# A change to a kernel

A Trainium2 kernel in raw Bass. Each change is traced through the code before it is run; then its result is given, and at the end why.

## The inputs

From the reference program:

~~~python
D_MODEL = 1024
BATCH = 1
SEQ = 512
DEPTH = 2
DEC_BATCH = 1
DEC_SEQ = 64
PAST_LEN = 256
CHUNK = 64
N_MEM = 256
HEAD_DIM = 64
SB_HEADS = 8
SB_WIDTH = SB_HEADS * HEAD_DIM
CONV_WIDTH = 256
CONV_K = 3
HG_HEADS = 4
HG_WIDTH = HG_HEADS * HEAD_DIM
MIX_WIDTH = SB_WIDTH + CONV_WIDTH + HG_WIDTH
MEM_HEADS = 4
MEM_HEAD_DIM = D_MODEL // MEM_HEADS
D_FF = 2816
Q_BLOCK = 128
N_SUBLAYERS = 4
EPS = 1e-6
F_FLOOR = 1e-30
IN_SPLITS = (SB_WIDTH,) * 3 + (CONV_WIDTH,) * 3 + (HG_WIDTH,) * 4
IN_WIDTH = sum(IN_SPLITS)
IN_OFFSETS = tuple(int(o) for o in np.cumsum(IN_SPLITS)[:-1])
kernel_name = "hybrid_stream_sb_conv_hgrn2_step"
_drawn_inputs = setup_inputs
def setup_inputs(seed: int = 0) -> dict:
    key = jax.random.key(seed)
    ks = jax.random.split(key, 32)
    f32 = jnp.float32
    def nrm(k, shape, scale=1.0):
        return jax.random.normal(k, shape, f32) * scale
    def wt(k, shape, fan_in):
        return jax.random.normal(k, shape, f32) * fan_in ** -0.5
    def gain(k, shape):
        return 1.0 + 0.01 * jax.random.normal(k, shape, f32)
    return {
        "x_prompt": nrm(ks[0], (BATCH, SEQ, D_MODEL)),
        "x_sample": nrm(ks[1], (DEC_BATCH, DEC_SEQ, D_MODEL)),
        "mem_prompt": nrm(ks[2], (BATCH, N_MEM, D_MODEL)),
        "cache_sb_k": nrm(ks[3], (DEPTH, DEC_BATCH, PAST_LEN, SB_HEADS, HEAD_DIM)),
        "cache_sb_v": nrm(ks[4], (DEPTH, DEC_BATCH, PAST_LEN, SB_HEADS, HEAD_DIM)),
        "cache_mem_k": nrm(ks[5], (DEPTH, DEC_BATCH, N_MEM, MEM_HEADS, MEM_HEAD_DIM)),
        "cache_mem_v": nrm(ks[6], (DEPTH, DEC_BATCH, N_MEM, MEM_HEADS, MEM_HEAD_DIM)),
        "state_conv": nrm(ks[7], (DEPTH, DEC_BATCH, CONV_K - 1, CONV_WIDTH)),
        "state_hgrn": nrm(ks[8], (DEPTH, DEC_BATCH, HG_HEADS, HEAD_DIM, HEAD_DIM), 0.5),
        "norm_pre": gain(ks[9], (DEPTH, N_SUBLAYERS, D_MODEL)),
        "norm_post": gain(ks[10], (DEPTH, N_SUBLAYERS, D_MODEL)),
        "ffn1_gu": wt(ks[11], (DEPTH, D_MODEL, 2 * D_FF), D_MODEL),
        "ffn1_down": wt(ks[12], (DEPTH, D_FF, D_MODEL), D_FF),
        "w_in": wt(ks[13], (DEPTH, D_MODEL, IN_WIDTH), D_MODEL),
        "conv_w": wt(ks[14], (DEPTH, CONV_K, CONV_WIDTH), CONV_K),
        "hg_lb": nrm(ks[15], (DEPTH, HG_WIDTH), 0.1),
        "hg_norm": gain(ks[16], (DEPTH, HG_WIDTH)),
        "w_out": wt(ks[17], (DEPTH, MIX_WIDTH, D_MODEL), MIX_WIDTH),
        "mem_norm": gain(ks[18], (DEPTH, D_MODEL)),
        "w_mk": wt(ks[19], (DEPTH, D_MODEL, D_MODEL), D_MODEL),
        "w_mv": wt(ks[20], (DEPTH, D_MODEL, D_MODEL), D_MODEL),
        "w_mq": wt(ks[21], (DEPTH, D_MODEL, D_MODEL), D_MODEL),
        "w_mo": wt(ks[22], (DEPTH, D_MODEL, D_MODEL), D_MODEL),
        "ffn2_gu": wt(ks[23], (DEPTH, D_MODEL, 2 * D_FF), D_MODEL),
        "ffn2_down": wt(ks[24], (DEPTH, D_FF, D_MODEL), D_FF),
    }
def setup_inputs(seed=0):
    import zlib
    import numpy as np
    out = dict(_drawn_inputs(seed))
    spreads = {}
    factors = {'norm_post': 3.597, 'hg_norm': 8.0, 'mem_norm': 4.87, 'cache_sb_k': 3.784}
    for name, (base, spread) in spreads.items():
        noise = np.random.default_rng([zlib.crc32(name.encode()), seed]).standard_normal(out[name].shape)
        drawn = base * np.exp(spread * noise) if base else spread * noise
        out[name] = __import__('jax').numpy.asarray(drawn.astype(out[name].dtype))
    for name, factor in factors.items():
        out[name] = (out[name] * factor).astype(out[name].dtype)
    return out
~~~

## The kernel

This version passes the check below. Parts that the changes do not touch are left out, as marked.

~~~python
from contextlib import ExitStack
import concourse.bass as bass
from concourse import mybir
F32 = mybir.dt.float32
F32R = mybir.dt.float32r
BF16 = mybir.dt.bfloat16
U8 = mybir.dt.uint8
ALU = mybir.AluOpType
ACT = mybir.ActivationFunctionType
AX = mybir.AxisListType
P = 128
D = 1024
DEPTH = 2
KD = D // P
SEQ, DEC, PAST, NMEM = 512, 64, 256, 256
T = SEQ + DEC
HT = T // 2
FF = 2816
# ... lines 19 to 21 left out
NCH = SEQ // P
EPS = 1e-6
# ... lines 24 to 36 left out
TILES = {"F1": 2 * KF, "D1": KD, "IN": NIN, "OUT": KD, "MK": 0, "MVQ": KD, "MO": KD, "F2": 2 * KF, "D2": KD}
NT = sum(TILES.values())
# ... lines 39 to 56 left out
LATE = [("C", 0, U_HEAD, 4, 0), ("C", 1, U_HEAD, 5, 1), ("K", 0, U_HEAD, 6, 2), ("V", 0, U_HEAD, 7, 3),
# ... lines 58 to 73 left out
def tile_base(l, phase):
    names = [p[0] for p in PHASES]
    return l * NT + sum(TILES[n] for n in names[:names.index(phase)])
# ... lines 77 to 83 left out
HALF = [slice(0, HT), slice(HT, T)]
# ... lines 85 to 88 left out
def hybrid_trunk(nc, i, o):
    ctx = ExitStack()
    with ctx:
# ... lines 92 to 99 left out
        G = H + 2 * KD * T
# ... lines 101 to 136 left out
        xtok = place("xtok", [P, NCH + 1, D], F32, G)
# ... lines 138 to 144 left out
        M = W + 6 * KU * P
        sq = place("sq", [P, 2, T], F32, M)
        sqp = place("sqp", [P, 4, HT], F32, M)
        sq7 = place("sq7", [P, T], F32, M + 3 * T)
# ... lines 149 to 154 left out
        sacc_s = place("sacc_s", [P, 4 * DEC], F32, M + 4 * T + 2 * P)
        acc = place("acc", [P, T], F32, M + 5 * T)
        rinv = place("rinv", [P, T], F32, M + 6 * T)
        k_rows = [place("k_rows0", [P, 2, 512], F32, g + 9216), place("k_rows2", [P, 2, 512], F32, M), place("k_rows4", [P, 512], F32, M + 5 * T)]
        pr = place("pr", [P, NCH + 1, NMEM], F32, M)
        pT = [place("pT0", [P, 2, T], F32, G + 4608 + 6 * T), place("pT1", [P, 2, T], F32, M + (NCH + 1) * NMEM)]
# ... lines 161 to 164 left out
        small = place("small", [P, 80], F32, m0 + 1064)
        identb = place("identb", [P, P], BF16, m0 + 1144)
        negb = place("negb", [P, P], BF16, m0 + 1208)
        ident, ntri, nones, ones, bones = (cst[:, n, :] for n in range(5))
        eps = small[:, 0:1]
        lbv = small[:, 1:5]
        oml = small[:, 5:9]
# ... lines 172 to 177 stand in the diff
        rrec = small[:, 65:73]
        past = small[:, 73:77]
        PS = ctx.enter_context(nc.psum_tensor("PS", [P, 8, 512], F32))
        BK = [PS[:, n, :] for n in range(8)]
        PX = [PS[:, 2 * n:2 * n + 2, :] for n in range(2)]
        YT = [PS[:, 4 * n:4 * n + 2, :] for n in range(2)]
        PL = [PS[:, 4 + 2 * n:6 + 2 * n, :] for n in range(2)]
        PW = [PS[:, 2 + 3 * n:5 + 3 * n, :] for n in range(2)]
        def sem(name):
            return ctx.enter_context(nc.semaphore(name))
# ... lines 188 to 192 left out
        unit_d = sem("unit_products_done")
        tile_e = sem("psum_tile_emptied")
        mkv_e = sem("memory_tile_emptied")
        psq_r, acc_r, sq7_r, pms_r, pye_r = (sem(n) for n in (
            "post_square_ready", "post_squares_added", "last_tile_squared", "post_mean_square", "post_root_estimated"))
        qsq_r, qsq_d, qye_r, rs_r = (sem(n) for n in ("pre_square_ready", "pre_square_summed", "pre_root_estimated", "pre_root_ready"))
        six_d = sem("seventh_tile_half_done")
        qadd_r = sem("second_half_squares_added")
        half_d, half_e = sem("last_tile_half_done"), sem("last_tile_half_emptied")
        x_r, hi_r, lo_r = sem("x_ready"), sem("h_hi_ready"), sem("h_lo_ready")
        y_r = sem("y_scaled")
# ... lines 204 to 228 left out
            sem(n) for n in ("mem_loaded", "mem_squares", "mem_root", "mem_normed", "mem_transposed", "m_hi_ready", "m_lo_ready"))
        ck_l, cv_l, side_d, bank3_e, kr_s = (
            sem(n) for n in ("cache_k_loaded", "cache_v_loaded", "side_transposes_done", "bank_3_emptied", "mem_k_stored"))
# ... lines 232 to 238 stand in the diff
        gpre = lambda l, n, k: par[:, (l * 4 + n) * 8 + k:(l * 4 + n) * 8 + k + 1]
        gpost = lambda l, n, k: par[:, 64 + (l * 4 + n) * 8 + k:64 + (l * 4 + n) * 8 + k + 1]
        gmem = lambda l, k: par[:, 128 + l * 8 + k:129 + l * 8 + k]
# ... lines 242 to 247 left out
        def part(ap, n, second):
            w = 1 << n
            c0 = w // 2 * second
            if n < LEVELS:
                return ap[:, :, :].rearrange("p c (n w) -> p (c n) w", w=w)[:, :, c0:c0 + w // 2]
            return ap[:, :, 0:SEQ].rearrange("p c (n w) -> p c n w", w=w)[:, :, :, c0:c0 + w // 2]
        flat = lambda pair: pair.rearrange("p b t -> p (b t)")
        halves = lambda ap: ap.rearrange("p (h t) -> p h t", h=2)
        POST = {"D1": 0, "OUT": 1, "MO": 2, "D2": 3}
# ... lines 257 to 262 stand in the diff
            def view(w):
                return w.rearrange("(k p) m -> p k m", p=P)
            sp.dma_start(cst[:, :, :], i["cf"].rearrange("n p m -> p n m")).then_inc(id_l, 16)
            for c in range(4):
                cols = slice(c * 256, (c + 1) * 256)
                sp.dma_start(xtok[:, 0:NCH, cols], i["x_prompt"][0].rearrange("(b p) d -> p b d", p=P)[:, :, cols]).then_inc(xin_l[c], 16)
                sp.dma_start(xtok[0:DEC, NCH, cols], i["x_sample"][0][:, cols]).then_inc(xin_l[c], 16)
            def load(u, kt, src):
                if u >= NW:
                    sp.wait_ge(unit_d, u - NW + 1)
                sp.dma_start(raw[:, u % NW, 0:kt * P].rearrange("p (k m) -> p k m", k=kt), src).then_inc(w_l[u % NW], 16)
            def ffn_weights(l, pu, pd, gu, dn):
                v, a = view(gu[l]), unit_base(l, pu)
                for n in range(2 * KF):
                    c0 = n % 2 * FF + n // 2 * P
                    load(a + n, KD, v[:, :, c0:c0 + P])
                v, a = view(dn[l]), unit_base(l, pd)
                for n in range(2 * KD):
                    load(a + n, KU, v[:, n % 2 * KU:(n % 2 + 1) * KU, n // 2 * P:(n // 2 + 1) * P])
            def columns(w, l, a, tiles):
                v = view(i[w][l])
                for n, m in enumerate(tiles):
                    load(a + n, KD, v[:, :, m * P:(m + 1) * P])
            for l in range(DEPTH):
                ffn_weights(l, "F1", "D1", i["ffn1_gu"], i["ffn1_down"])
                columns("w_in", l, unit_base(l, "IN"), [*range(NIN - NHG, NIN), *range(12, 18), *range(12)])
                columns("w_out", l, unit_base(l, "OUT"), range(KD))
                columns("w_mk", l, unit_base(l, "MK"), range(KD))
                for m in range(KD):
                    columns("w_mv", l, unit_base(l, "MVQ") + 2 * m, [m])
# ... lines 293 to 298 stand in the diff
            def products(kt, out, lhs, rhs, first, last):
                n = 0
                for k in range(kt):
                    for a, b in ((0, 0), (0, 1), (1, 0)):
                        m = mm(out, lhs(a, k), rhs(b, k), start=(first and n == 0), stop=(last and n == 3 * kt - 1))
                        n += 1
                return m
            wt = lambda s: (lambda part, k: (whi, wlo)[part](s, slice(k * P, (k + 1) * P)))
            def pieces(ws, slot, h, k, hi, lo, k0, first, last, gate=None):
                for n, (a, b) in enumerate(((0, 0), (1, 0), (0, 1))):
# ... lines 309 to 312 left out
                    m = mm(PL[slot][:, h, 0:HT], wt(ws)(a, k), (hi, lo)[b][:, k0 + k, HALF[h]],
                           start=(first and n == 0), stop=(last and n == 2))
                return m
            def unit(u, slot, ws, hi, lo, kt=KD, k0=0, first=True, last=True, middle=None, order=None):
# ... lines 317 to 326 left out
                m.then_inc(unit_d, 1)
            def wide_unit(u, slot, ws, two, kt=KD, k0=0, first=True, last=True, middle=None):
                pe.wait_ge(wlo_r, u + 1)
                for k in range(kt):
# ... lines 331 to 334 left out
                    for j, (c0, c1) in enumerate(WIDE):
                        mm(PW[slot][:, j, 0:c1 - c0], wt(ws)(0, k), row[:, c0:c1], start=begin, stop=end and j == 2, skip_group_check=True)
                    for j in range(2):
                        m = mm(PW[slot][:, j, 0:HT], wt(ws)(1, k), row[:, HALF[j]], start=False, stop=end, skip_group_check=True)
                m.then_inc(unit_d, 1)
            def post_begin(pn, h):
                pe.wait_ge(acc_r, added_before(pn + 1) - (1 if pn % 4 == 2 and h == 0 else 0))
                mm(PX[1][:, h, 0:HT], ones, acc[:, HALF[h]], start=True, stop=False, skip_group_check=True)
            def post_sum(pn, h):
                pe.wait_ge(sq7_r, 2 * pn + h + 1)
                mm(PX[1][:, h, 0:HT], ones, sq7[:, HALF[h]], start=False, stop=True, skip_group_check=True).then_inc(pms_r, 1)
            def pre_sum(pn, h, k):
                if pn and h == 0 and k == 0:
                    pe.wait_ge(rs_r, 2 * pn)
                pe.wait_ge(qsq_r, upto(pn, h, k))
                mm(PX[0][:, h, 0:HT], ones, sqp[:, piece(pn, h, k) % 4, :], start=(k == 0), stop=(k == KD - 1)).then_inc(qsq_d, 1)
            def pre_sum_second(pn):
                pe.wait_ge(qadd_r, pn)
                mm(PX[0][:, 1, 0:HT], ones, second_home(pn)[:, 0, :], start=True, stop=True).then_inc(qsq_d, 1)
            def close(pn, units, hi, lo, kt):
                for h in range(2):
                    for s, (u, k0) in enumerate(units):
                        if h == 0:
                            pe.wait_ge(wlo_r, u + 1)
                        for k in range(kt):
# ... lines 360 to 366 stand in the diff
                    if h == 0:
                        m.then_inc(half_d, 1)
            def close_two(pn, a, t, hi, lo):
                for h in range(2):
                    for s in range(2):
# ... lines 372 to 375 left out
                        for k in range(KD):
                            m = pieces(u % NW, s, h, k, hi, lo, 0, k == 0, k == KD - 1)
                            if h == 1 and s == 0 and k == 0:
                                post_begin(pn, 0)
                                post_sum(pn, 0)
                        m.then_inc(unit_d if h else (six_d, half_d)[s], 1)
            def opening(pn, a, t):
                pe.wait_ge(wlo_r, a + 1)
                if pn == 0:
                    for k in range(KD):
                        for h in range(2):
                            m = pieces(a % NW, 0, h, k, h_hi, h_lo, 0, k == 0, k == KD - 1, gate=upto(pn, h, k))
                        if k == KD - 1:
                            m.then_inc(unit_d, 1)
# ... lines 390 to 396 left out
                    m.then_inc(unit_d, 1)
                    return
                pe.wait_ge(tile_e, t - 1)
                for h in range(2):
                    for k in range(KD):
                        m = pieces(a % NW, 0, h, k, h_hi, h_lo, 0, k == 0, k == KD - 1, gate=upto(pn, h, k))
                        if h == 1 and k == KD - 1:
                            m.then_inc(unit_d, 1)
# ... lines 405 to 410 left out
                    if h == 0:
                        pe.wait_ge(half_e, pn)
# ... lines 413 to 417 left out
                    if h == 1:
                        m.then_inc(unit_d, 1)
# ... lines 420 to 444 left out
            for k in range(KD):
                pe.wait_ge(xin_l[k // 2], 32)
                if k >= 2:
                    pe.wait_ge(x_r, 2 * (k - 1))
# ... lines 449 to 455 left out
            for l in range(DEPTH):
# ... lines 457 to 480 left out
                def level(n):
# ... lines 482 to 487 left out
                    for c in range(NXA if n < LEVELS else NCH):
                        nt, c0 = rows(c), c * P
# ... lines 490 to 504 left out
                def chunk(c):
                    nt, c0 = rows(c), c * P
# ... lines 507 to 536 left out
                def late(j):
                    kind, n, _, _, bank = LATE[j]
# ... lines 539 to 555 left out
                def scores(n):
# ... lines 557 to 561 left out
                    if kind == "S":
                        for u in range(2):
                            z = BK[2 * (n % 2) + u]
                            for e in (0, 64):
                                own = proj[e:e + 64, Q0 + 2 * q + u, SEQ:T]
                                mm(z[e:e + 64, 0:PAST], own, kpast[e:e + 64, 2 * q + u, :], start=True, stop=True, skip_group_check=True)
                                mm(z[e:e + 64, PAST:PAST + DEC], own, proj[e:e + 64, K0 + 2 * q + u, SEQ:T], start=False, stop=True,
                                   skip_group_check=True)
# ... lines 570 to 719 left out
                def side(kind, n):
                    bank3_free((kind, n))
                    for q in range(2):
                        for b in range(2):
                            if kind == "C":
                                src = mtok[:, b, (2 * n + q) * P:(2 * n + q + 1) * P]
                            elif kind == "K":
                                src = mk_p[:, 4 * (n % 2) + 2 * q + b, n // 2 * P:(n // 2 + 1) * P]
                            else:
                                src = mvT[:, 2 * q + b, n % 2 * P:(n % 2 + 1) * P]
                            m = nc.tensor.transpose(BK[3][:, (2 * q + b) * P:(2 * q + b + 1) * P], src, ident)
                    m.then_inc(side_d, 1)
                def x_scores(h):
                    pe.wait_ge(tile_e, t + 2 * h + 2)
                    if h == 0:
                        pe.wait_ge(rs_r, 2 * (pn + 1))
# ... lines 736 to 745 left out
                def x_turn(h):
                    pe.wait_ge(pn_r, NXA * (MH * l + h + 1))
# ... lines 748 to 770 left out
                for kind, m in X_ORDER:
# ... lines 772 to 778 left out
                    if m == 0:
                        pe.wait_ge(x_r, upto(pn, 1, 0))
# ... lines 781 to 788 left out
                    beside = {2 + 4 * n: lambda job=job: side(*job) for n, job in enumerate(X_SIDE.get(m, []))}
# ... lines 790 to 797 left out
                a, t = unit_base(l, "MO"), tile_base(l, "MO")
                pe.wait_ge(xalo_r, 8 * (l + 1) - 1)
                for m in range(KD - 2):
                    if m >= 2:
                        pe.wait_ge(tile_e, t + m - 1)
# ... lines 803 to 818 stand in the diff
            chain = [0]
            def link(ins):
                chain[0] += 1
                ins.then_inc(ach, 1)
                act.wait_ge(ach, chain[0])
            def split(c, words, turn=0):
                act.wait_ge(w_l[c % NW], turn * 32 + 16 * (c // NW + 1))
                A(whi(c % NW, slice(0, words)), rawu(c % NW, slice(0, words)), ACT.Copy).then_inc(whi_r, 1)
            def upcoming(u):
                if u < NU:
                    split(u, unit_words(u))
            def keep_part(to, slot):
                A(to, flat(PS[:, 3 + 3 * slot:5 + 3 * slot, :])[:, HT:HT + T], ACT.Copy).then_inc(part_r, 1)
            def pre_piece(pn, h, k):
                l, n, j = pn // 4, pn % 4, piece(pn, h, k)
                act.wait_ge(x_r, 2 * (k + 1) if pn == 0 else upto(pn, h, k))
                A(h_hi[:, k, HALF[h]], x[:, k, HALF[h]], ACT.Copy, scale=gpre(l, n, k)).then_inc(hi_r, 1)
                if pn and h:
                    A(second_home(pn)[:, k, :], x[:, k, HALF[h]], ACT.Square).then_inc(qsq_r, 1)
# ... lines 838 to 840 left out
                A(sqp[:, j % 4, :], x[:, k, HALF[h]], ACT.Square).then_inc(qsq_r, 1)
            def pre_root(pn, h):
                act.wait_ge(qsq_d, summed_before(pn) + KD + h if pn else upto(pn, h, KD - 1))
                link(A(rinv[:, HALF[h]], PX[0][:, h, 0:HT], ACT.Ln, scale=1.0 / D, bias=eps))
                A(rinv[:, HALF[h]], rinv[:, HALF[h]], ACT.Exp, scale=-0.5).then_inc(qye_r, 1)
            def post_square(pn, m):
                if m == 0:
                    to = acc[:, :]
                else:
                    if m >= 3:
                        act.wait_ge(acc_r, added_before(pn) + m - 2)
                    to = sq[:, m % 2, :]
                if pn % 4 in (0, 3):
                    A(to, y[:, m, :], ACT.Square).then_inc(psq_r, 1)
                else:
                    A(halves(to), PL[m % 2][:, :, 0:HT], ACT.Square).then_inc(psq_r, 1)
            def seventh_square(pn, h):
                act.wait_ge(acc_r, added_before(pn) + KD - 4)
                A(sq[:, 0, HALF[h]], PL[0][:, h, 0:HT], ACT.Square).then_inc(psq_r, 1)
            def last_square(pn, h):
                A(sq7[:, HALF[h]], PL[1][:, h, 0:HT], ACT.Square).then_inc(sq7_r, 1)
            def post_root(pn, h):
                act.wait_ge(pms_r, 2 * pn + h + 1)
                link(A(rinv[:, HALF[h]], PX[1][:, h, 0:HT], ACT.Ln, scale=1.0 / D, bias=eps))
                A(rinv[:, HALF[h]], rinv[:, HALF[h]], ACT.Exp, scale=-0.5).then_inc(pye_r, 1)
            def close(pn, t, e, beside):
                act.wait_ge(half_d, pn + 1)
                last_square(pn, 0)
                act.wait_ge(tile_e, t)
                post_root(pn, 0)
                if -1 in beside:
                    beside[-1]()
                for j in range(2 * KD):
                    if pn < 4 * DEPTH - 1:
                        pre_piece(pn + 1, j // KD, j % KD)
                    if j in beside:
                        beside[j]()
                if KD + KD in beside:
                    beside[KD + KD]()
            def raw_tile(to, a, slot):
                act.wait_ge(unit_d, a + 1)
                A(halves(to), PL[slot][:, :, 0:HT], ACT.Copy).then_inc(tile_e, 1)
            def square_b(pn, e):
                act.wait_ge(unit_d, e)
                last_square(pn, 1)
            def ffn(l, pu, pd, pn, f):
                a, t = unit_base(l, pu), tile_base(l, pu)
                nc.scalar.preload_act_table_set("silu_and_others")
                def pair(n, words=KD * P, turn=0):
                    if n:
                        split(a + 2 * n + 2, words, turn)
                    if n:
                        act.wait_ge(unit_d, turn * 6 + (a + 2 * n + 1))
# ... lines 894 to 897 left out
                    if n:
                        act.wait_ge(unit_d, turn * 6 + (a + 2 * n + 2))
# ... lines 900 to 902 left out
                    A(a_hi[:, at, :], ut[:, :].rearrange("p (o t) -> p o t", o=1), ACT.Copy).then_inc(ahi_r, 1)
# ... lines 904 to 911 left out
                b = unit_base(l, pd)
                e = b + 2 * KD
                for m in range(KD - 1):
                    upcoming(b + 2 * m + 2)
                    upcoming(b + 2 * m + 3)
                    act.wait_ge(unit_d, b + 2 * m + 2)
                    keep_part((ut, gt)[m % 2][:, :], m % 2)
                    act.wait_ge(tile_e, tile_base(l, pd) + m + 1)
# ... lines 920 to 926 stand in the diff
                    9: lambda: pre_root(pn + 1, 0), 15: lambda: upcoming(e + 2),
                    16: lambda: (raw_tile(proj[:, IN_PLACE[0], :] if pu == "F1" else sg, e, 0), pre_root(pn + 1, 1))})
            act.dma_start(gst1[0:64, :], i["norm_pre"].rearrange("l n (k p) -> (l n k) p", p=P)).then_inc(cst_l, 16)
            act.dma_start(gst1[64:128, :], i["norm_post"].rearrange("l n (k p) -> (l n k) p", p=P)).then_inc(cst_l, 16)
# ... lines 931 to 945 left out
            A(lt[:, 2:6], lt[:, 2:6], ACT.Exp).then_inc(par_r, 1)
            for l in range(DEPTH):
# ... lines 948 to 950 left out
                def late(j):
                    kind, n, _, _, bank = LATE[j]
# ... lines 953 to 955 left out
                    elif kind == "K":
                        to = k_rows[2][0:DEC, :] if n == NCH else k_rows[n // 2][:, n % 2, :]
# ... lines 958 to 961 left out
                for m in range(NIN):
                    if m == U_NORM:
# ... lines 964 to 967 left out
                        A(hE[:, :, :], hE[:, :, :], ACT.Exp, scale=-0.5).then_inc(ors_r, 1)
# ... lines 969 to 982 left out
                    if m == U_SIG:
                        act.wait_ge(tile_e, tile_base(l, "IN") + 4)
                        hf = proj[:, HF0:HF0 + 2, :]
                        A(kf[:, :, :], hf, ACT.Sigmoid, scale=-1.0).then_inc(sig_r, 1)
                        A(bT[:, :, :], hf, ACT.Sigmoid).then_inc(sig_r, 1)
                        nc.scalar.preload_act_table_set("natural_log_exp_and_others")
                    if m == U_LN:
                        act.wait_ge(f_r, l + 1)
                        A(hE[:, :, :], bT[:, :, :], ACT.Ln).then_inc(ln_r, 1)
                        A(hQK[0][:, :, :], hQK[1][:, :, :], ACT.Ln, scale=1.0 / LN_SPLIT).then_inc(ln_r, 1)
                    if m == U_GATE:
                        act.wait_ge(tile_e, tile_base(l, "IN") + NHG)
# ... lines 995 to 997 left out
                    if m == U_ITOK:
                        act.wait_ge(it_d, l + 1)
                        A(itok[:, 0:NCH, :].rearrange("p b n -> p (b n)"), flat(PX[0]), ACT.Copy).then_inc(it_e, 1)
                        A(itok[0:DEC, NCH, :], BK[2][0:DEC, 0:256], ACT.Copy).then_inc(it_e, 1)
                    if 0 < m - U_LEV <= LEVELS:
# ... lines 1003 to 1005 left out
                        A(part(hE, n, 1), part(hE, n, 1), ACT.Exp).then_inc(e_r, 1)
                    if m == U_KEND:
                        act.wait_ge(e_in, (LEVELS + 1) * (l + 1))
                        A(hE[:, :, :], hE[:, :, :], ACT.Exp, scale=-1.0).then_inc(e_r, 1)
                    if m == U_QDEC:
                        act.wait_ge(kk_r, l + 1)
                        A(hE[:, :, :], bT[:, :, :], ACT.Exp).then_inc(e_r, 1)
                    if m == U_KTOK:
                        act.wait_ge(kt_d, l + 1)
                        A(kotok[:, 0:NCH, :].rearrange("p b n -> p (b n)"), flat(PX[0]), ACT.Copy).then_inc(kt_e, 1)
# ... lines 1016 to 1032 left out
                def turned(n):
                    kind = SB_JOBS[n][0]
                    act.wait_ge(wt_d, NB * l + n + 1)
                    if n >= 2:
                        act.wait_ge(av_d, NB * l + n - 1)
                    src, dst = PS[:, 4:6, :], at_wT[n % 2]
                    if kind == "S":
                        dst = dst[:, :].rearrange("p (u t) -> p u t", u=2)
                        A(dst[:, :, 0:2 * P], src[:, :, 0:2 * P], ACT.Copy)
                        A(dst[0:DEC, :, 2 * P:3 * P], src[0:DEC, :, 2 * P:3 * P], ACT.Copy).then_inc(wt_e, 1)
                    else:
                        w_ = 2 * SB_WIDTH[kind]
                        A(dst[:, 0:w_], flat(src)[:, 0:w_], ACT.Copy).then_inc(wt_e, 1)
# ... lines 1046 to 1094 left out
                for m in range(KD - 1):
                    act.wait_ge(unit_d, a + m + 1)
# ... lines 1097 to 1101 left out
                def mem_k(m):
                    act.wait_ge(unit_d, e + m + 1)
                    A(mk_p[:, m, :], PL[m % 2][:, 0, 0:NMEM], ACT.Copy).then_inc(mkv_e, 1)
# ... lines 1105 to 1125 left out
                def x_exp(h):
                    for b in range(NXA):
# ... lines 1128 to 1130 left out
                        A(pr[0:nt, b, :], BK[b // 2][0:nt, b % 2 * NMEM:(b % 2 + 1) * NMEM], ACT.Exp,
                          scale=1.0 / 16.0, bias=mx[0:nt, b:b + 1], accum_out=rsum[0:nt, b:b + 1]).then_inc(xe_r, 1)
                def x_keep(h):
                    act.wait_ge(pt_d, 3 * (MH * l + h) + 1)
                    A(pT[h % 2][:, 0, 0:SEQ], BK[0], ACT.Copy).then_inc(pt_e, 1)
                    act.wait_ge(pt_d, 3 * (MH * l + h) + 3)
                    A(pT[h % 2][:, :, SEQ:T], BK[2][:, 0:2 * DEC].rearrange("p (c t) -> p c t", c=2), ACT.Copy).then_inc(pt_e, 1)
                def x_hi(n):
# ... lines 1139 to 1141 left out
                    A(xo_hi[:, n, SEQ:T], out[:, 1, 0:DEC], ACT.Copy).then_inc(xahi_r, 1)
                for kind, m in X_ORDER:
# ... lines 1144 to 1150 left out
                    act.wait_ge(unit_d, a + 2 * m + 1)
                    A(mvT[:, m % 4, :], BK[3][:, 0:NMEM], ACT.Copy).then_inc(bank3_e, 1)
# ... lines 1153 to 1166 left out
                for m in range(KD - 2):
                    act.wait_ge(unit_d, a + m + 1)
# ... lines 1169 to 1174 left out
                close(pn, tile_base(l, "MO"), e, {
                    -1: lambda: (act.wait_ge(unit_d, e - 1), seventh_square(pn, 1)),
                    0: lambda: act.wait_ge(acc_r, added_before(pn + 1)),
                    1: lambda: square_b(pn, e), 3: lambda: upcoming(e + 1), 5: lambda: post_root(pn, 1),
                    9: lambda: pre_root(pn + 1, 0), 15: lambda: upcoming(e + 2),
                    16: lambda: (raw_tile(sg, e, 0), pre_root(pn + 1, 1))})
# ... lines 1181 to 1189 stand in the diff
            chain = [0]
            def link(ins):
                chain[0] += 1
                ins.then_inc(dch, 1)
                v.wait_ge(dch, chain[0])
            f32 = lambda ap: ap.bitcast(F32)
            def split(c, words, turn=0):
                v.wait_ge(whi_r, turn * 6 + (c + 1))
                w_ = slice(0, words)
                TT(wlo(c % NW, w_), rawu(c % NW, w_), f32(whi(c % NW, w_)), ALU.subtract).then_inc(wlo_r, 1)
            def upcoming(u):
                if u < NU:
                    split(u, unit_words(u))
            def low_piece(pn, h, k):
                v.wait_ge(hi_r, upto(pn, h, k))
                STT(h_lo[:, k, HALF[h]], x[:, k, HALF[h]], gpre(pn // 4, pn % 4, k), f32(h_hi[:, k, HALF[h]]),
                    ALU.mult, ALU.subtract).then_inc(lo_r, 1)
            def newton(sums, h):
                g_, r_ = gt[:, HALF[h]], rinv[:, HALF[h]]
                link(STT(g_, sums[:, h, 0:HT], D * EPS, r_, ALU.add, ALU.mult))
                link(STT(g_, g_, -0.5 / D, r_, ALU.mult, ALU.mult))
                return STT(r_, g_, 1.5, r_, ALU.add, ALU.mult)
            def pre_root(pn, h):
                v.wait_ge(qye_r, 2 * pn + h + 1)
                newton(PX[0], h).then_inc(rs_r, 1)
                v.wait_ge(rs_r, 2 * pn + h + 1)
            def add_second(pn):
                to = second_home(pn)
                v.wait_ge(qsq_r, upto(pn, 1, KD - 1))
                for n in (4, 2):
                    link(TT(to[:, 0:n, :], to[:, 0:n, :], to[:, n:2 * n, :], ALU.add))
                TT(to[:, 0, :], to[:, 0, :], to[:, 1, :], ALU.add).then_inc(qadd_r, 1)
            def post_root(pn, h):
                v.wait_ge(pye_r, 2 * pn + h + 1)
                link(newton(PX[1], h))
            def wide_sum(out, slot, part):
                return TT(halves(out), PW[slot][:, 0:2, 0:HT], halves(part), ALU.add)
            def y_gain(pn, m):
                v.wait_ge(psq_r, squares_before(pn) + m + 1)
                TS(y[:, m, :], y[:, m, :], gpost(pn // 4, pn % 4, m), None, ALU.mult)
            def y_tile(pn, m):
                v.wait_ge(psq_r, squares_before(pn) + m + 1)
                TS(halves(y[:, m, :]), PL[m % 2][:, :, 0:HT], gpost(pn // 4, pn % 4, m), None, ALU.mult).then_inc(tile_e, 1)
            def seventh_y(pn, h):
                v.wait_ge(psq_r, squares_before(pn) + KD - 1 + h)
                ins = TS(y[:, KD - 2, HALF[h]], PL[0][:, h, 0:HT], gpost(pn // 4, pn % 4, KD - 2), None, ALU.mult)
                if h:
                    ins.then_inc(tile_e, 1)
            def last_y(pn, h):
                v.wait_ge(sq7_r, 2 * pn + h + 1)
                TS(y[:, KD - 1, HALF[h]], PL[1][:, h, 0:HT], gpost(pn // 4, pn % 4, KD - 1), None,
                   ALU.mult).then_inc(tile_e if h else half_e, 1)
# ... lines 1242 to 1248 stand in the diff
                        if k + 1 < KD:
# ... lines 1250 to 1261 stand in the diff
                def pair(n, words=KD * P, turn=0):
                    if n:
                        split(a + 2 * n + 2, words, turn)
                    if n:
# ... lines 1266 to 1268 left out
                        TT(gt[:, :], gt[:, :], rinv[:, :], ALU.mult).then_inc(gt_r, 1)
                    else:
                        v.wait_ge(tile_e, t + 1)
                        TT(gt[:, :], sg[:, :], rinv[:, :], ALU.mult).then_inc(gt_r, 1)
                    split(a + 2 * n + 3, words, turn)
                    if n:
# ... lines 1275 to 1277 left out
                        TT(ut[:, :], ut[:, :], rinv[:, :], ALU.mult).then_inc(ut_r, 1)
                        v.wait_ge(ut_r, turn * 3 + ((KF - 1) * f + n))
                    else:
                        v.wait_ge(unit_d, a + 2)
                        TT(halves(ut[:, :]), PL[1][:, :, 0:HT], halves(rinv[:, :]), ALU.mult).then_inc(tile_e, 1)
# ... lines 1283 to 1297 left out
                b = unit_base(l, pd)
# ... lines 1299 to 1305 left out
                        y_gain(pn, m - 1)
                y_gain(pn, KD - 2)
                upcoming(e)
                v.wait_ge(half_d, pn + 1)
# ... lines 1310 to 1317 stand in the diff
                add_second(pn + 1)
                pre_root(pn + 1, 0)
                pre_root(pn + 1, 1)
            nc.vector.memset(eps, EPS).then_inc(dch, 1)
# ... lines 1322 to 1326 left out
            for k in range(KD):
                v.wait_ge(xt_d, k + 1)
                nc.vector.tensor_copy(x[:, k, 0:SEQ], PL[k % 2][:, 0, :]).then_inc(x_r, 1)
                nc.vector.tensor_copy(x[:, k, SEQ:T], PL[k % 2][:, 1, 0:DEC]).then_inc(x_r, 1)
                if k >= KD - 2:
                    upcoming(k - (KD - 2))
            v.wait_ge(x_r, 2 * KD)
            for k in range(KD):
                for h in range(2):
                    low_piece(0, h, k)
            upcoming(2)
            v.wait_ge(par_r, 2)
            link(TT(lt[:, 0:2], par[:, 156:158], par[:, 158:160], ALU.max))
            link(TT(lt[:, 2:4], par[:, 156:158], lt[:, 0:2], ALU.subtract))
# ... lines 1341 to 1357 left out
            for l in range(DEPTH):
# ... lines 1359 to 1363 left out
                def forget():
# ... lines 1365 to 1372 left out
                    TS(bt, bt, LN_SPLIT, None, ALU.max).then_inc(f_r, 1)
                def scan():
                    v.wait_ge(ln_r, 2 * (l + 1))
                    link(TT(hE[:, :, :], hE[:, :, :], hQK[0][:, :, :], ALU.add))
                    for c in range(2):
                        for b in range(NXA):
                            c0, n = b * P, rows(b)
# ... lines 1380 to 1634 left out
                for m in range(KD - 2):
                    v.wait_ge(unit_d, a + m + 1)
# ... lines 1637 to 1650 left out
                v.wait_ge(y_s, 48 * (l + 1))
# ... lines 1652 to 1654 left out
        def _(pool):
            def add_squares(pn):
                whole = KD - 2 if pn % 4 == 2 else KD - 1
                for m in range(1, whole):
# ... lines 1659 to 1661 left out
                    nc.gpsimd.tensor_tensor(acc[:, :], acc[:, :], sq[:, m % 2, :], ALU.add).then_inc(acc_r, 1)
                if whole < KD - 1:
                    pool.wait_ge(acc_r, added_before(pn) + whole - 1)
                    for h in range(2):
                        pool.wait_ge(psq_r, squares_before(pn) + whole + 1 + h)
                        nc.gpsimd.tensor_tensor(acc[:, HALF[h]], acc[:, HALF[h]], sq[:, 0, HALF[h]], ALU.add).then_inc(acc_r, 1)
            dma = pool.dma_start
            dma(lst[:, :, :], i["lm"].rearrange("n p m -> p n m")).then_inc(lm_l, 16)
            for l in range(DEPTH):
                add_squares(4 * l)
                pool.wait_ge(tile_e, tile_base(l, "IN"))
                for c in range(2):
                    with nc.allow_non_contiguous_dma(reason="two rows of the convolution's state, feature-major"):
                        dma(past[:, 2 * c:2 * c + 2], i["state_conv"][l, 0][:, c * P:(c + 1) * P].rearrange("r p -> p r")).then_inc(conv_l, 16)
                dma(st_s[:, :, :], i["state_hgrn"][l, 0].rearrange("(j e) k v -> (e k) j v", j=2)).then_inc(s0_l, 16)
                pool.wait_ge(hs_r, NXA * (l + 1))
                pool.wait_ge(ho_e, NXA * (l + 1))
                dma(kpast_tok[:, :, :], i["cache_sb_k"][l, 0].rearrange("(b p) h d -> p b (h d)", p=P)).then_inc(kc_l, 16)
                dma(vpast[:, :, :], i["cache_sb_v"][l, 0].rearrange("(b p) h d -> p b (h d)", p=P)).then_inc(cache_l, 16)
                dma(o["hg_p"][l, 0].rearrange("(j e) k v -> (e k) j v", j=2), st_p[:, :, :]).then_inc(hst_s, 16)
                dma(o["hg_s"][l, 0].rearrange("(j e) k v -> (e k) j v", j=2), st_s[:, :, :]).then_inc(hst_s, 16)
                def reset_row(row, ones_at):
                    c0 = 0
                    for c in (*ones_at, 1024):
# ... lines 1686 to 1688 left out
                        c0 = c + 1
# ... lines 1690 to 1692 left out
                for c in range(2):
                    with nc.allow_non_contiguous_dma(reason="two rows of the convolution's state, feature-major"):
                        dma(o["conv_p"][l, 0][:, c * P:(c + 1) * P].rearrange("r p -> p r"), proj[:, C0 + c, SEQ - 2:SEQ]).then_inc(mixst_s, 16)
                        dma(o["conv_s"][l, 0][:, c * P:(c + 1) * P].rearrange("r p -> p r"), proj[:, C0 + c, T - 2:T]).then_inc(mixst_s, 16)
                pool.wait_ge(unit_d, unit_base(l, "OUT"))
# ... lines 1698 to 1701 left out
                dma(mtok[:, :, :], i["mem_prompt"][0].rearrange("(b p) d -> p b d", p=P)).then_inc(mem_l, 16)
                pool.wait_ge(late_e, NLATE * (l + 1))
                k_out = o["sb_k_p"][l, 0].rearrange("(b p) h d -> p b (h d)", p=P)
                for b in range(2):
                    dma(k_out[:, 2 * b:2 * b + 2, :], k_rows[b][:, :, :]).then_inc(kout_s, 16)
                dma(o["sb_k_s"][l, 0].rearrange("p h d -> p (h d)"), k_rows[2][0:DEC, :]).then_inc(kout_s, 16)
                pool.wait_ge(vt_e, 2 * (l + 1))
                dma(o["sb_v_p"][l, 0].rearrange("(b p) h d -> p b (h d)", p=P), vtok[:, 0:NCH, :]).then_inc(y_s, 16)
                dma(o["sb_v_s"][l, 0].rearrange("p h d -> p (h d)"), vtok[0:DEC, NCH, :]).then_inc(y_s, 16)
# ... lines 1711 to 1713 left out
                pool.wait_ge(y_s, 48 * l + 32)
                dma(mv_s[:, :, :], i["cache_mem_v"][l, 0].rearrange("(b p) h d -> p b (h d)", p=P)).then_inc(cv_l, 16)
                add_squares(4 * l + 1)
                pool.wait_ge(mt_d, 4 * (l + 1))
                dma(mtok[:, :, :], i["cache_mem_k"][l, 0].rearrange("(b p) h d -> p b (h d)", p=P)).then_inc(ck_l, 16)
                pool.wait_ge(bank3_e, NXB * l + X_BANK.index(("K", 3)) + 1)
                dma(o["mem_k"][l, 0].rearrange("(b p) h d -> p b (h d)", p=P), mtok[:, :, :]).then_inc(kr_s, 16)
                pool.wait_ge(bank3_e, NXB * (l + 1))
# ... lines 1722 to 1731 stand in the diff
            pool.wait_ge(kr_s, 16 * DEPTH)
_INS = ["x_prompt", "x_sample", "mem_prompt", "cache_sb_k", "cache_sb_v", "cache_mem_k", "cache_mem_v", "state_conv",
        "state_hgrn", "norm_pre", "norm_post", "ffn1_gu", "ffn1_down", "w_in", "conv_w", "hg_lb", "hg_norm", "w_out",
        "mem_norm", "w_mk", "w_mv", "w_mq", "w_mo", "ffn2_gu", "ffn2_down"]
_OUTS = [("y_p", (1, SEQ, D)), ("y_s", (1, DEC, D)),
         ("sb_k_p", (DEPTH, 1, SEQ, SBH, HD)), ("sb_v_p", (DEPTH, 1, SEQ, SBH, HD)),
         ("conv_p", (DEPTH, 1, 2, 256)), ("hg_p", (DEPTH, 1, 4, 64, 64)),
         ("mem_k", (DEPTH, 1, NMEM, MH, MHD)), ("mem_v", (DEPTH, 1, NMEM, MH, MHD)),
         ("sb_k_s", (DEPTH, 1, DEC, SBH, HD)), ("sb_v_s", (DEPTH, 1, DEC, SBH, HD)),
         ("conv_s", (DEPTH, 1, 2, 256)), ("hg_s", (DEPTH, 1, 4, 64, 64))]
def constants():
    import numpy as np
    s, t = np.arange(P)[:, None], np.arange(P)[None, :]
    cf = np.stack([s == t, -1.0 * (s >= t), -np.ones((P, P)), np.ones((P, P)), s // 64 == t // 64]).astype(np.float32)
# ... lines 1746 to 1748 left out
def kernel(**inputs):
# ... lines 1750 to 1757 left out
    for name, a in given.items():
        arrays[f"in_{name}_dram"] = a
        ins[name] = nc.dram_tensor(f"in_{name}_dram", a.shape, _mybir.dt.from_np(a.dtype), kind="ExternalInput").ap()
    for n, (name, shape) in enumerate(_OUTS):
        outs[name] = nc.dram_tensor(f"out_{n}_dram", shape, _mybir.dt.from_np(_np.dtype("float32")), kind="ExternalOutput").ap()
# ... lines 1763 to 1765 left out
~~~

## The check

Each version is built for the chip and then run in the instruction-level simulator with its race detector on. The run must end, and the outputs must be finite and agree with the reference within bounds. A version can fail by a data race, a semaphore race, a deadlock, NaN or inf, wrong values, a read of memory that it has not written, or a refusal by the build. The simulator fills memory that was never written with NaN and refuses most reads of bytes that still belong to an earlier tile.

## Change 1, to the kernel above

~~~diff
--- before.py
+++ after.py
@@ -172,6 +172,7 @@
         lt = small[:, 9:21]
         mss = small[:, 21:23]
         mroot, mnew = small[:, 34:36], small[:, 36:38]
+        tok_r, tok_g = small[:, 38:41], small[:, 41:44]
         ebl = small[:, 24:34]
         mx = small[:, 49:57]
         rsum = small[:, 57:65]
@@ -232,7 +233,11 @@
         xs_d, mx_r, xe_r, pn_r, pt_d, pt_e, pv_e, xa_d, xahi_r, xalo_r = (
             sem(n) for n in ("x_scores_done", "x_max_ready", "x_exp_ready", "x_probs_ready", "probs_transposed",
                              "probs_emptied", "second_probs_emptied", "x_attended", "x_attended_hi", "x_attended_lo"))
-        yt_d, yt_e, y_s = sem("y_transposed"), sem("y_emptied"), sem("y_stored")
+        yt_d, yo_r, y_s = sem("y_transposed"), sem("output_rows_ready"), sem("y_stored")
+        xt2_d, xo_r = sem("first_tokens_transposed"), [sem(f"first_output_rows_ready{b}") for b in range(2)]
+        xs_t, xk_r = sem("x_rows_transposed"), sem("x_rows_kept")
+        y7_r, tms_d, tye_r, trs_r = (sem(n) for n in (
+            "last_rows_scaled", "token_mean_squares", "token_root_estimated", "token_root_ready"))
         rawu = lambda s, c: raw[:, s, c]
         whi = lambda s, c: w_hi[:, s, c]
         wlo = lambda s, c: w_lo[:, s, c]
@@ -257,6 +262,11 @@
         NU = DEPTH * UNITS
         NXA = NCH + 1
         rows = lambda b: P if b < NCH else DEC
+        LAST = 4 * DEPTH - 1
+        EARLY = 2 * P
+        LATE_AT = [2 * P, 3 * P, T - P]
+        LATE_PS = [[(0, 1), (3, 2)], [(4, 5), (6, 7)], [(0, 1), (3, 2)]]
+        EARLY_PS = [(4, 5), (6, 7)]
         block = ctx.enter_context(nc.Block())
         @block.sync
         def _(sp):
@@ -293,6 +303,17 @@
                     columns("w_mq", l, unit_base(l, "MVQ") + 2 * m + 1, [m])
                 columns("w_mo", l, unit_base(l, "MO"), range(KD))
                 ffn_weights(l, "F2", "D2", i["ffn2_gu"], i["ffn2_down"])
+            for j in range(3):
+                for f in range(2):
+                    cols = slice(512 * f, 512 * (f + 1))
+                    sp.wait_ge(yo_r, 2 * j + f + 1)
+                    to = o["y_p"][0][LATE_AT[j]:LATE_AT[j] + P, cols] if j < 2 else o["y_s"][0][:, cols]
+                    sp.dma_start(to, xtok[0 if j < 2 else P - DEC:P, 2 + j, cols]).then_inc(y_s, 16)
+            for b in range(2):
+                for f in range(2):
+                    cols = slice(512 * f, 512 * (f + 1))
+                    sp.wait_ge(xo_r[b], f + 1)
+                    sp.dma_start(o["y_p"][0][b * P:(b + 1) * P, cols], xtok[:, b, cols]).then_inc(y_s, 16)
         @block.tensor
         def _(pe):
             mm = nc.tensor.matmul
@@ -360,7 +381,8 @@
                             m = pieces(u % NW, 1, h, k, hi, lo, k0, s == 0 and k == 0, s == len(units) - 1 and k == kt - 1)
                             if h == 1 and s == 0 and k == 0:
                                 post_begin(pn, 0)
-                                post_begin(pn, 1)
+                                if pn < LAST:
+                                    post_begin(pn, 1)
                                 post_sum(pn, 0)
                         if h == 1:
                             m.then_inc(unit_d, 1)
@@ -803,16 +825,45 @@
                     unit(a + m, m % 2, (a + m) % NW, xo_hi, xo_lo, middle={KD - 1: last_attended} if m == 0 else None)
                 close_two(pn, a, t, xo_hi, xo_lo)
                 ffn(l, "F2", "D2", 4 * l + 3, 2 * l + 1)
-            post_sum(4 * DEPTH - 1, 1)
-            for b in range(NXA):
-                pe.wait_ge(x_r, 2 * KD * 4 * DEPTH + KD * (1 if b < 2 else 2))
-                if b >= 2:
-                    pe.wait_ge(yt_e, b - 1)
-                if b == 0:
-                    pe.wait_ge(rs_r, 8 * DEPTH)
-                for k in range(KD):
-                    m = nc.tensor.transpose(YT[b % 2][0:rows(b), k // 4, k % 4 * P:(k % 4 + 1) * P], x[:, k, b * P:b * P + rows(b)], ident)
-                m.then_inc(yt_d, 1)
+            def turned(src, c0, f, bank):
+                for k in range(4 * f, 4 * f + 4):
+                    m = nc.tensor.transpose(BK[bank][:, k % 4 * P:(k % 4 + 1) * P], src[:, k, c0:c0 + P], ident)
+                return m
+            def token_sums():
+                pe.wait_ge(half_e, LAST + 1)
+                pe.wait_ge(sq7_r, 2 * LAST + 2)
+                for j, c0 in enumerate(LATE_AT):
+                    mm(BK[6][:, j:j + 1], acc[:, c0:c0 + P], ones[:, 0:1], start=True, stop=False, skip_group_check=True)
+                    m = mm(BK[6][:, j:j + 1], sq7[:, c0:c0 + P], ones[:, 0:1], start=False, stop=True, skip_group_check=True)
+                m.then_inc(tms_d, 1)
+            pe.wait_ge(rs_r, 8 * DEPTH)
+            pe.wait_ge(tile_e, NT * DEPTH - 1)
+            for j in range(3):
+                for f in range(2):
+                    py, px = LATE_PS[j][f]
+                    if (j, f) == (0, 1):
+                        pe.wait_ge(x_r, 2 * KD * 4 * DEPTH + KD)
+                    if (j, f) == (1, 1):
+                        pe.wait_ge(y7_r, 1)
+                    if j == 2:
+                        pe.wait_ge(xk_r, f + 1)
+                    turned(x, LATE_AT[j], f, px).then_inc(xs_t, 1)
+                    if (j, f) == (0, 0):
+                        continue
+                    if (j, f) == (0, 1):
+                        turned(y, LATE_AT[0], 0, LATE_PS[0][0][0]).then_inc(yt_d, 1)
+                        token_sums()
+                        pe.wait_ge(y7_r, 1)
+                    if (j, f) == (1, 1):
+                        pe.wait_ge(trs_r, 1)
+                    if j == 2:
+                        pe.wait_ge(yo_r, f + 1)
+                    turned(y, LATE_AT[j], f, py).then_inc(yt_d, 1)
+            for b in range(2):
+                pe.wait_ge(yo_r, 3 + b)
+                pe.wait_ge(xk_r, 3 + b)
+                for f in range(2):
+                    turned(x, b * P, f, EARLY_PS[b][f]).then_inc(xt2_d, 1)
         @block.scalar
         def _(act):
             A = nc.scalar.activation
@@ -920,7 +971,7 @@
                     post_square(pn, m)
                 upcoming(e)
                 if e == NU:
-                    close(pn, tile_base(l, pd), e, {-1: lambda: (square_b(pn, e), post_root(pn, 1))})
+                    close(pn, tile_base(l, pd), e, {-1: lambda: square_b(pn, e)})
                     return
                 close(pn, tile_base(l, pd), e, {
                     3: lambda: square_b(pn, e), 4: lambda: upcoming(e + 1), 5: lambda: post_root(pn, 1),
@@ -1181,9 +1232,20 @@
                 act.wait_ge(y_s, 48 * (l + 1))
                 act.wait_ge(kr_s, 16 * (l + 1))
                 ffn(l, "F2", "D2", 4 * l + 3, 2 * l + 1)
-            for b in range(NXA):
-                act.wait_ge(yt_d, b + 1)
-                A(xtok[0:rows(b), b, :], YT[b % 2][0:rows(b), :, :].rearrange("p b t -> p (b t)"), ACT.Copy).then_inc(yt_e, 1)
+            def keep_rows(j, f):
+                act.wait_ge(xs_t, 2 * j + f + 1)
+                A(xtok[:, 2 + j, 512 * f:512 * (f + 1)], BK[LATE_PS[j][f][1]], ACT.Copy).then_inc(xk_r, 1)
+            keep_rows(0, 0)
+            keep_rows(0, 1)
+            act.wait_ge(tms_d, 1)
+            link(A(tok_r, BK[6][:, 0:3], ACT.Ln, scale=1.0 / D, bias=eps))
+            A(tok_r, tok_r, ACT.Exp, scale=-0.5).then_inc(tye_r, 1)
+            for j in range(1, 3):
+                for f in range(2):
+                    keep_rows(j, f)
+            for f in range(2):
+                act.wait_ge(xt2_d, f + 1)
+                A(xtok[:, 0, 512 * f:512 * (f + 1)], BK[EARLY_PS[0][f]], ACT.Copy).then_inc(xo_r[0], 1)
         @block.vector
         def _(v):
             TT, TS, STT = nc.vector.tensor_tensor, nc.vector.tensor_scalar, nc.vector.scalar_tensor_tensor
@@ -1242,7 +1304,6 @@
             def update(pn, weight, beside):
                 def scaled(h, k):
                     TT(y[:, k, HALF[h]], y[:, k, HALF[h]], rinv[:, HALF[h]], ALU.mult).then_inc(y_r, 1)
-                last = pn == 4 * DEPTH - 1
                 for h in range(2):
                     scaled(h, 0)
                     for k in range(KD):
@@ -1250,12 +1311,37 @@
                             scaled(h, k + 1)
                         v.wait_ge(y_r, 2 * KD * pn + KD * h + k + 1)
                         STT(x[:, k, HALF[h]], y[:, k, HALF[h]], weight, x[:, k, HALF[h]], ALU.mult, ALU.add).then_inc(x_r, 1)
-                        if k and not last:
+                        if k:
                             low_piece(pn + 1, h, k - 1)
                         if KD * h + k in beside:
                             beside[KD * h + k]()
-                    if not last:
-                        low_piece(pn + 1, h, KD - 1)
+                    low_piece(pn + 1, h, KD - 1)
+            def last_update():
+                early = slice(0, EARLY)
+                def scaled(k):
+                    TT(y[:, k, early], y[:, k, early], rinv[:, early], ALU.mult).then_inc(y_r, 1)
+                scaled(0)
+                for k in range(KD):
+                    if k + 1 < KD:
+                        scaled(k + 1)
+                    v.wait_ge(y_r, 2 * KD * LAST + k + 1)
+                    STT(x[:, k, early], y[:, k, early], 0.5, x[:, k, early], ALU.mult, ALU.add).then_inc(x_r, 1)
+                v.wait_ge(unit_d, NU)
+                TS(y[:, KD - 1, HALF[1]], PL[1][:, 1, 0:HT], gpost(LAST // 4, LAST % 4, KD - 1), None, ALU.mult).then_inc(y7_r, 1)
+                v.wait_ge(tye_r, 1)
+                link(STT(tok_g, BK[6][:, 0:3], D * EPS, tok_r, ALU.add, ALU.mult))
+                link(STT(tok_g, tok_g, -0.25 / D, tok_r, ALU.mult, ALU.mult))
+                STT(tok_r, tok_g, 0.75, tok_r, ALU.add, ALU.mult).then_inc(trs_r, 1)
+                v.wait_ge(trs_r, 1)
+                for j in range(3):
+                    for f in range(2):
+                        v.wait_ge(yt_d, 2 * j + f + 1)
+                        v.wait_ge(xk_r, 2 * j + f + 1)
+                        to = xtok[:, 2 + j, 512 * f:512 * (f + 1)]
+                        STT(to, BK[LATE_PS[j][f][0]], tok_r[:, j:j + 1], to, ALU.mult, ALU.add).then_inc(yo_r, 1)
+                for f in range(2):
+                    v.wait_ge(xt2_d, 2 + f + 1)
+                    nc.vector.tensor_copy(xtok[:, 1, 512 * f:512 * (f + 1)], BK[EARLY_PS[1][f]]).then_inc(xo_r[1], 1)
             def ffn(l, pu, pd, pn, f, setup=None):
                 a, t = unit_base(l, pu), tile_base(l, pu)
                 o1 = "p (o t) -> p o t"
@@ -1310,8 +1396,7 @@
                 last_y(pn, 0)
                 post_root(pn, 0)
                 if e == NU:
-                    last_y(pn, 1)
-                    update(pn, 0.5, {3: lambda: post_root(pn, 1)})
+                    last_update()
                     return
                 update(pn, 0.5, {4: lambda: last_y(pn, 1), 6: lambda: upcoming(e + 1), 7: lambda: post_root(pn, 1)})
                 upcoming(e + 2)
@@ -1722,10 +1807,7 @@
                 dma(o["mem_v"][l, 0].rearrange("(b p) h d -> p b (h d)", p=P), mv_p[:, :, :]).then_inc(y_s, 16)
                 add_squares(4 * l + 2)
                 add_squares(4 * l + 3)
-            for b in range(NXA):
-                pool.wait_ge(yt_e, b + 1)
-                dma(o["y_p"][0][b * P:(b + 1) * P, :] if b < NCH else o["y_s"][0], xtok[0:rows(b), b, :]).then_inc(y_s, 16)
-            pool.wait_ge(y_s, 48 * DEPTH + 16 * NXA)
+            pool.wait_ge(y_s, 48 * DEPTH + 16 * 10)
             pool.wait_ge(kout_s, 48 * DEPTH)
             pool.wait_ge(mixst_s, 64 * DEPTH)
             pool.wait_ge(hst_s, 32 * DEPTH)
~~~

### Trace

1. Hunks in order.
- `small` gains `tok_r` (columns 38:41) and `tok_g` (41:44).
- `yt_e` goes. `yo_r`, `xt2_d`, `xo_r[0..1]`, `xs_t`, `xk_r`, `y7_r`, `tms_d`, `tye_r` and `trs_r` come.
- New constants: LAST=7, EARLY=256, LATE_AT=[256, 384, 448], and the bank tables `LATE_PS` and `EARLY_PS`.
- SP gains ten output DMAs that increment `y_s`.
- PE `close` drops `post_begin(pn, 1)` for pn 7. The PE tail drops `post_sum(7, 1)` and gains token-major transposes of x and y, plus token sums in bank 6.
- ACT drops `post_root(7, 1)` and gains `keep_rows`, the root of the token sums, and two copies.
- DVE `update` loses its `last` case, and `last_update` replaces `last_y(7, 1)` and the final update.
- Pool loses its output DMAs and waits for ten more `y_s` groups.

2. Is `small[:, 38:44]` free? The printed uses are `eps` 0:1, `lbv` 1:5, `oml` 5:9, `lt` 9:21, `mss` 21:23, `ebl` 24:34, `mroot` and `mnew` 34:38, `mx` 49:57, `rsum` 57:65, `rrec` 65:73 and `past` 73:77. Columns 38:44 overlap none of these.

3. Output DMAs. For j=0 and 1, tokens 256:384 and 384:512 come from slots 2 and 3. For j=2, slot 4 holds tokens 448:576, so rows 64:128 are tokens 512:576, which is what `xtok[P - DEC:P, 4]` sends. Slots 0 and 1 supply tokens 0:256. There are 6 + 4 = 10 DMAs, so `48 * DEPTH + 16 * 10` = 256 is reachable. Do the new `y_s` increments meet an older wait? The first needs `yo_r` 1, at the end of DVE's program, after its `y_s` 96 wait and after ACT's. No confusion follows.

4. Opening counts of the PE tail. `rs_r` 16 is pre_root(7, 1), so banks 0 and 1 (PX[0]) have been read. `tile_e` NT*DEPTH-1 is tile 6 of the last D2, so PW[0] (banks 2 to 4) and PW[1] are emptied. The last tile no longer increments `tile_e`, and no printed wait needs that count. `x_r` starts at 16 and gains 16 per sublayer, so it stands at 128 before LAST. 128 + 8 = 136 is the eighth early update, and `last_update` makes exactly eight increments. `y_r` stands at 112, and the waits are 113 to 120.

5. (j, f)=(0, 0): x tokens 256:384 go to bank 1 while DVE may be writing `x[:, k, 0:256]`. These bytes are disjoint, and the late columns keep their pre-update value as intended. (0, 1): x goes to bank 2 after `x_r` 136, hence after DVE's newton read bank 2. The y transpose goes to bank 0. Its rows k=0..3 were finished by `y_gain` before the DVE instructions that signal `x_r`. The second y transpose goes to bank 3 after `y7_r`. `post_begin(7, 1)` is gone, so bank 3 holds no open sum.

6. Token sums. `half_e` 8 covers DVE's read of bank 6 in `last_y(7, 0)`. `sq7_r` 16 covers ACT's reads of banks 6 and 7. `acc` was waited for in `post_begin(7, 0)`. Does `start=True` on column 1 destroy column 0? The Trainium skill, PSUM, says a first matmul clears the bank's bits and not its data. Each column's two matmuls are adjacent, so every sum completes before the next clear. The form is K=128, M=128, N=1, legal with the output tokens on partitions.

7. The root. ACT forms r0 from sum/D + eps. DVE computes (sum + D*EPS)*r0, multiplies by -0.25/D*r0, adds 0.75 and multiplies by r0. That is half of the usual Newton value, which supplies the 0.5 of the update. Links order the first two results, and `trs_r` orders the third. The output x + (y*gain)*r/2 is right.

8. Bank reuse.
- j=1, f=0 uses 4 and 5, emptied with PW.
- j=1, f=1 writes x to bank 7 after `y7_r` and the earlier `sq7_r` 16. It writes y to bank 6 after `trs_r`, when the sums have been read.
- j=2 writes 1 and 0 after `xk_r` 1 and `yo_r` 1, then 2 and 3 after `xk_r` 2 and `yo_r` 2.
- The early rows reuse 4/5 after `yo_r` 3 and `xk_r` 3, and 6/7 after counts 4 and 4.

Every PE overwrite is guarded. Final copies: ACT waits for `xt2_d` 1 and 2, DVE for 3 and 4.

9. Could these waits form a cycle? PE needs `x_r` 136, which needs only DVE's early work. `sq7_r` 16 needs ACT after `unit_d` NU. `y7_r` needs the same count. ACT's `tms_d` comes from PE before PE waits for `y7_r`. `tye_r` then frees DVE, which gives `trs_r`. PE then continues, with `xk_r` 1 and 2 already given. No cycle.

10. `xtok` memory. ACT writes slot 2 after `xs_t` 1, issued after all weight matmuls. The Trainium skill, TensorE, says matmuls complete in order, so their activation reads are done. The places of `y`, `ut`, `gt` and `a_hi` are in omitted lines, so nothing is concluded there. `keep_rows` precedes the STT on the same slot through `xk_r`. SP reads after `yo_r` or `xo_r`.

11. The last half tile sits in `PL[1][:, 1, 0:HT]`, which is bank 7. ACT: `square_b` does `act.wait_ge(unit_d, e)` and then `last_square(pn, 1)`, which reads bank 7 and gives `sq7_r` 16. DVE, in the new code: `v.wait_ge(unit_d, NU)`, then `TS(y[:, KD - 1, HALF[1]], PL[1][:, 1, 0:HT], ...)`, which reads bank 7 too. The replaced `last_y(7, 1)` had `v.wait_ge(sq7_r, 2 * pn + h + 1)`, that is, 16. Does anything else order the two?

12. DVE's earlier waits in this stretch are `half_d` 8, `sq7_r` 15, `pye_r` 15, its own links on `dch`, and `y_r`. ACT gives `sq7_r` 15 and `pye_r` 15 before `square_b`, so neither covers the second square. `tye_r`, which would imply it, is waited for only after the TS. In the other direction ACT waits before its square for nothing that DVE gives at or after the TS. Both engines are released by the same PE increment: with h=1 still running over all K tiles, both can be parked on `unit_d` NU and start together on bank 7, all 128 partitions.

13. Both accesses are reads, so the bytes alone show no write hazard. The Trainium skill, PSUM, however, counts a ScalarE read beside a VectorE read of one bank and quadrant as a collision, with an error raised and wrong data. PE's later waits on `y7_r` and `sq7_r` protect its overwrite of bank 7 but not these two reads from each other. Elsewhere the two are ordered: `tok_r`'s Ln and the DVE STT on bank 6 go through `tye_r`, and the final copies use banks 4/5 against 6/7.

14. Weighing. Counts, arithmetic, output rows and PE bank reuse close. The only fault found is the unordered ACT and DVE reads of bank 7 after `unit_d` NU. It would be met before any output row is stored. The remaining doubt is whether the check reports two reads of a bank; if it looks only at bytes, the version would pass. The forecast is a PSUM bank conflict.

Verdict before the run: it fails with a data race (chance of passing: 44 in 100).

### Result

The version failed with a data race.

~~~text
PsumBankConflict: PSUM bank conflict (core 0): Activation READ(PS) and the earlier DVE READ(PS) both use PSUM bank 7, partitions 0-31, and nothing orders them: the earlier instruction is DVE instruction #2039 and engine Activation is only synchronized with DVE instructions through #2016.
Prior Instruction I-21287 : DVE TensorScalarPtr wait:S[unit_products_done]>=372 out=[dt.float32@y_two_51_set+8928:[[9216, 128], [1, 288]]] in=[dt.float32@PS_set+3584:[[4096, 128], [1, 288]], dt.float32@par_118_set+127:[[164, 128], [1, 1]]] op0=AluOpType.mult reverse0=False op1=AluOpType.bypass reverse1=False apply_transpose=False is_tensor_scalar_addr=False is_scalar_tensor_tensor=False is_tensor_tensor_scan=False negate_second_output=False  update:S[last_rows_scaled]++1
Current Instruction I-17893 : ACT Activation wait:S[unit_products_done]>=372 out=[dt.float32@sq7_100_set+288:[[576, 128], [1, 288]]] in=[dt.float32@PS_set+3584:[[4096, 128], [1, 288]], 0, 1, 0] func=ActivationFunctionType.Square  update:S[last_tile_squared]++1
~~~

## Trying a fix

Steps 11 to 13 found it: the message's earlier DVE `TensorScalarPtr` #2039 and current Activation `Square` both read bank 7 on `unit_products_done` 372, with DVE ordered only through #2016. The TS needs the square's `sq7_r` 16 again, which already implies `unit_d` NU.

~~~diff
--- before.py
+++ after.py
@@ -1327,5 +1327,5 @@
                     v.wait_ge(y_r, 2 * KD * LAST + k + 1)
                     STT(x[:, k, early], y[:, k, early], 0.5, x[:, k, early], ALU.mult, ALU.add).then_inc(x_r, 1)
-                v.wait_ge(unit_d, NU)
+                v.wait_ge(sq7_r, 2 * LAST + 2)
                 TS(y[:, KD - 1, HALF[1]], PL[1][:, 1, 0:HT], gpost(LAST // 4, LAST % 4, KD - 1), None, ALU.mult).then_inc(y7_r, 1)
                 v.wait_ge(tye_r, 1)
~~~

ACT's second `last_square` of `LAST` raises `sq7_r` to 16 after its bank 7 read, so the TS follows both that read and PE's last product. ACT needs nothing from DVE's later instructions to get there, so no cycle arises. The other ACT and DVE bank pairs in the tail are separate or ordered. What remains is a fault hidden behind this one, chiefly an overlap of `xtok` with a tile placed in lines left out. Chance of passing: 83 in 100.

The patched version stopped with an error in the simulator.

~~~text
RuntimeError: Attempt to update semaphore #220 y_stored but it's being used by a software dma
~~~

### A second try, on top of the first

The bank 7 fault is gone: the run now stops at an increment of `y_stored`, semaphore #220, which the message says a software DMA is using. Pool issues its `y_s` DMAs, such as the `sb_v_p`, `sb_v_s` and `mem_v` stores, through the software descriptor path. The change added ten `sp.dma_start(...).then_inc(y_s, 16)`, and SP's DMAs take the hardware path, so both kinds update one semaphore. The first such DMA is released by `yo_r` 1. Step 3 checked only the total, 96 + 160 = 256, not who increments. SP needs a semaphore of its own, with Pool's last wait split into `y_s` 96 and the new one at 160. Moving the DMAs back to Pool would undo part of the change. The other printed SP DMAs use `id_l`, `xin_l` and `w_l`, which no printed Pool DMA increments.

~~~diff
--- before.py
+++ after.py
@@ -236,5 +236,5 @@
         yt_d, yo_r, y_s = sem("y_transposed"), sem("output_rows_ready"), sem("y_stored")
         xt2_d, xo_r = sem("first_tokens_transposed"), [sem(f"first_output_rows_ready{b}") for b in range(2)]
-        xs_t, xk_r = sem("x_rows_transposed"), sem("x_rows_kept")
+        xs_t, xk_r, yo_s = sem("x_rows_transposed"), sem("x_rows_kept"), sem("output_rows_stored")
         y7_r, tms_d, tye_r, trs_r = (sem(n) for n in (
             "last_rows_scaled", "token_mean_squares", "token_root_estimated", "token_root_ready"))
@@ -309,10 +309,10 @@
                     sp.wait_ge(yo_r, 2 * j + f + 1)
                     to = o["y_p"][0][LATE_AT[j]:LATE_AT[j] + P, cols] if j < 2 else o["y_s"][0][:, cols]
-                    sp.dma_start(to, xtok[0 if j < 2 else P - DEC:P, 2 + j, cols]).then_inc(y_s, 16)
+                    sp.dma_start(to, xtok[0 if j < 2 else P - DEC:P, 2 + j, cols]).then_inc(yo_s, 16)
             for b in range(2):
                 for f in range(2):
                     cols = slice(512 * f, 512 * (f + 1))
                     sp.wait_ge(xo_r[b], f + 1)
-                    sp.dma_start(o["y_p"][0][b * P:(b + 1) * P, cols], xtok[:, b, cols]).then_inc(y_s, 16)
+                    sp.dma_start(o["y_p"][0][b * P:(b + 1) * P, cols], xtok[:, b, cols]).then_inc(yo_s, 16)
         @block.tensor
         def _(pe):
@@ -1808,5 +1808,6 @@
                 add_squares(4 * l + 2)
                 add_squares(4 * l + 3)
-            pool.wait_ge(y_s, 48 * DEPTH + 16 * 10)
+            pool.wait_ge(y_s, 48 * DEPTH)
+            pool.wait_ge(yo_s, 16 * 10)
             pool.wait_ge(kout_s, 48 * DEPTH)
             pool.wait_ge(mixst_s, 64 * DEPTH)
~~~

Each semaphore now serves one kind of DMA. SP issues 6 + 4 = 10 output DMAs, so `yo_s` ends at 160, and only that full total is waited for; `y_s` keeps its 48 per layer. One more semaphore must fit, and #220 near the end of the list suggests that it does. The run had already reached the output stores, so only the last rows, the final counts and the values remain untested, which leaves a modest risk. Chance of passing: 87 in 100.

The patched version passed the check.

The check confirms the patched version, which was not run on a chip. Both patches cure; the sole overlap lost is that of the two colliding reads, at the price of one more semaphore. Three phrases need correcting. "checked only the total": step 3 also looked at the older waits on `y_s`. "only the last rows": the first store, after `yo_r` 1, already met the refusal, so all ten were untested. "Pool's last wait": it is Pool's last `y_s` wait, and `kr_s` comes later. The room read from #220 was a guess.

## Why change 1 failed

The Trainium skill, PSUM, gives the first rule: ScalarE and VectorE reads of one bank and quadrant at the same time collide, finishing with an error status and mostly wrong data. The passing kernel was protected by `last_y(pn, 1)`, whose wait is on ACT's own square. In the change one PE increment releases both engines, so on a chip the two reads could collide; not run.

The second run gives the other rule: a semaphore in use by Pool's software DMAs may not be updated by another kind. The Trainium skill, DMA, puts SP's DMAs on hardware descriptors and Pool's on software ones, and advises a dedicated semaphore. Of this second fault only the simulator's refusal is shown; no run shows what a chip would do with the shared `y_s`. In the passing kernel every printed DMA that incremented `y_s` was Pool's, the output stores included.

The trace in hindsight. Steps 11 to 13 decided the first fault. The first run settles the doubt of step 14: the checker does report two reads of a bank, and it names partitions 0-31, the first quadrant of the 128. Step 3 missed the second fault. It asked whether the count 256 could be reached and whether an older wait could be confused, and concluded "No confusion follows", but not whether SP and Pool may share `y_s`; the run after the first try refused that. For the same reason step 14 is wrong that the version would pass a check that looks only at bytes: the refusal at `y_s` would still have stopped it. Step 10 left the places of `y`, `ut`, `gt` and `a_hi` open because their lines are omitted. The patched version keeps the same accesses and passed the check.

To carry over. When a change replaces a wait on another engine's read with a wait on the producer both share, check whether ScalarE and VectorE can then read the same PSUM bank and quadrant together; two reads already collide. When a DMA moves from Pool to SP or ACT, give it a semaphore that no software DMA uses.
